# A change to a kernel

A Trainium2 kernel in Tile. Each change is traced through the code before it is run; then its result is given, and at the end why.

## The inputs

From the reference program:

~~~python
D_MODEL = 1024
BATCH = 1
SEQ = 512
DEPTH = 1
CONV_DIM = D_MODEL
CONV_KERNEL = 31
SSM_EXPAND = 2
SSM_DIM = SSM_EXPAND * D_MODEL
SSM_HEAD_DIM = 64
SSM_HEADS = SSM_DIM // SSM_HEAD_DIM
SSM_GROUPS = 4
SSM_STATE = 128
SSM_CONV = 4
SSM_CHUNK = 128
SSM_BC = 2 * SSM_GROUPS * SSM_STATE
FFN_DIM = 2816
FFN_CONV = 3
DN_ALPHA = (2 * DEPTH) ** 0.25
DN_BETA = (8 * DEPTH) ** -0.25
LN_EPS = 1e-5
RMS_EPS = 1e-5
IN_SIZES = (2 * CONV_DIM, SSM_DIM, SSM_DIM + SSM_BC, SSM_HEADS, D_MODEL, D_MODEL)
IN_DIM = sum(IN_SIZES)
DEPTH_2 = 2
N_META = 16
MIX_WIDTH = D_MODEL
ATTN_WIDTH = MIX_WIDTH // 2
CONV_WIDTH = MIX_WIDTH - ATTN_WIDTH
HEAD_DIM = 64
N_Q_HEADS = ATTN_WIDTH // HEAD_DIM
N_KV_HEADS = 2
GROUP = N_Q_HEADS // N_KV_HEADS
KV_WIDTH = N_KV_HEADS * HEAD_DIM
CONV_GROUPS = 8
CONV_K = 3
WINDOW = 128
BLOCK = 128
LEAD_PAD = BLOCK - N_META
ROPE_THETA = 500000.0
ROT_DIM = HEAD_DIM // 4
D_FF = 4 * D_MODEL
IN_WIDTH = ATTN_WIDTH + 2 * KV_WIDTH + 3 * CONV_WIDTH
def setup_inputs(seed=0):
    out = dict(first_inputs(seed))
    for name, value in second_inputs(seed + 1).items():
        if name != "x":
            out[name + "_2"] = value
    return out
def setup_inputs(seed=0):
    import zlib
    import numpy as np
    out = dict(_drawn_inputs(seed))
    spreads = {}
    factors = {'conv_dw_b': 4.177,
     'conv_ln_g': 3.74,
     'conv_ln_b': 7.72,
     'ssm_conv_b': 6.191,
     'ssm_d': 6.994,
     'ssm_norm_w': 3.715,
     'ffn_dw_b': 6.411,
     'sinks_2': 8.0}
    for name, (base, spread) in spreads.items():
        noise = np.random.default_rng([zlib.crc32(name.encode()), seed]).standard_normal(out[name].shape)
        drawn = base * np.exp(spread * noise) if base else spread * noise
        out[name] = __import__('jax').numpy.asarray(drawn.astype(out[name].dtype))
    for name, factor in factors.items():
        out[name] = (out[name] * factor).astype(out[name].dtype)
    return out
~~~

## The kernel

This version passes the check below. Parts that the changes do not touch are left out, as marked.

~~~python
from contextlib import ExitStack
import numpy as np
import concourse.bass as bass
import concourse.tile as tile
from concourse import mybir
from concourse._compat import with_exitstack
F32 = mybir.dt.float32
F32R = mybir.dt.float32r
BF16 = mybir.dt.bfloat16
I32 = mybir.dt.int32
AF = mybir.ActivationFunctionType
ALU = mybir.AluOpType
AX = mybir.AxisListType
PSUM = bass.MemoryType.PSUM
ALPHA = float(2.0 ** 0.25)
SHUF = list(range(8, 16)) + list(range(0, 8)) + list(range(16, 32))
VEC = [
    ("ln_in_g", 0, 8), ("ln_in_b", 0, 8), ("conv_dw_w", 0, 248), ("conv_dw_b", 0, 8),
    ("conv_ln_g", 0, 8), ("conv_ln_b", 0, 8), ("ssm_conv_w", 0, 96), ("ssm_conv_b", 0, 24),
    ("ssm_norm_w", 0, 16), ("ssm_d", 0, 16), ("ssm_dt_bias", 0, 1), ("ssm_a_log", 0, 1),
    ("ln1_g", 0, 8), ("ln1_b", 0, 8), ("ffn_dw_w", 0, 132), ("ffn_dw_b", 0, 44),
    ("ln2_g", 0, 8), ("ln2_b", 0, 8),
# ... lines 23 to 27 left out
VOFF = {}
NV = 0
# ... lines 30 to 32 left out
C_ID, C_ONE = 0, 128
C_COS, C_SIN = 256, 256 + 528
NC32 = 256 + 2 * 528
B_ID, B_SSD, B_ATT, B_SEL = 0, 128, 256, 512
# ... lines 37 to 39 left out
SEGX = [(16, 256, 128, 2), (272, 256, 128, 2)]
CH = 16
NBLK = 8 * 72 + 64 + 128 + 64 + 8 * 44 + 22 * 12 + 2 * (8 * 18 + 64 + 8 * 32 + 32 * 8 + 16 * 4)
NCHUNK = (NBLK + CH - 1) // CH
class Weights:
    def __init__(self, g, src, order):
        self.g, self.src, self.order = g, src, order
        self.raw, self.units, self.held = {}, {}, set()
        self.loaded = self.done = 0
    def hold(self, skip, n):
        u = (len(self.order) + 7) // 8 + skip
        assert u >= self.done, (u, self.done)
        self.held |= set(range(u, u + n))
    def load(self, parts):
        g, c = self.g, self.loaded
        self.loaded += 1
        r = self.raw[c] = g.wraw.tile([128, 2, 8, 128], F32, tag="raw", name="raw")
        src = self.src[c].rearrange("p (u k m) -> p u k m", u=2, k=8)
        n = 2 // parts
        for i in range(0, 2, n):
            g.dma(g.nc.sync, r[:, i:i + n], src[:, i:i + n])
            yield
    def _ahead(self, unit):
# ... lines 63 to 66 left out
        while self.done < min(2 * self.loaded, unit + (HAH if self.done in self.held else AHEAD)):
# ... lines 68 to 71 left out
            else:
                hi = g.whi.tile([128, 8, 128], F32R, tag="whi", name="whi")
                lo = g.wlo.tile([128, 8, 128], F32R, tag="wlo", name="wlo")
# ... lines 75 to 79 left out
    def take(self, desc):
        n = len(self.order)
        assert n < NBLK
        if n % 8 == 0:
            with self.g.tc.high_priority(offset=PRIO if n else P0):
                self._ahead(n // 8)
            self.units.pop(n // 8 - 1, None)
        self.order.append(desc)
        hi, lo = self.units[n // 8]
        return hi[:, n % 8], lo[:, n % 8]
# ... lines 90 to 92 left out
def block_kernel(ctx, tc, xin, meta, wst, wdt, vec, c32, c16, out, order):
# ... lines 94 to 96 left out
    pool = lambda n, b, **k: ctx.enter_context(tc.tile_pool(name=n, bufs=b, **k))
# ... lines 98 to 103 left out
    def A(name, dt=F32R):
        return new(pa, [128, 2, 528], dt, "A", name)
    def F(name, dt=F32):
        tag = FTAG.get(name, "Fe")
        return new(pfs[tag], [128, 528], dt, tag, name)
    turn = {"side": True, "pm": 0, "px": 0}
    def PM(name="pm"):
        turn["pm"] += 1
        z = not turn["side"] and turn["pm"] % 3 == 0
        return new(pz if z else pm, [128, 512], F32, "pz" if z else "pm", name)
    def PX(name="px"):
        turn["px"] += 1
        z = turn["side"] and turn["px"] % 2 == 0
        return new(pz if z else px, [128, 512], F32, "pz" if z else "px", name)
    def S(shape, name, dt=F32):
        return sm.tile(shape, dt, tag=name, name=name)
    DEP = mybir.DependencyInfo(mybir.DependencyClass.NoSync, mybir.DependencyReason.DATA)
    tags, taken, last_in = {}, set(), {}
    def new(pool_, shape, dt, tag, name):
        t = pool_.tile(shape, dt, tag=tag, name=name)
        tags[t.tensor.name] = tag
        return t
    def first(r, o):
        n = o.tensor.name
        if n in tags and n not in taken:
            taken.add(n)
            tag = tags[n]
            if tag in last_in:
                tc.add_manual_dep(r.ins, last_in[tag], DEP, reason="slot order")
            last_in[tag] = r.ins.name
        return r
    def tt(o, a, b, op):
        return first(nc.vector.tensor_tensor(o, a, b, op=op), o)
    def stt(o, a, c, b, op0, op1):
        return first(nc.vector.scalar_tensor_tensor(o, a, c, b, op0=op0, op1=op1), o)
    def ts(o, a, c, d, **k):
        return first(nc.vector.tensor_scalar(o, a, c, d, **k), o)
    def act(o, a, f, **k):
        return first(nc.scalar.activation(o, a, f, **k), o)
    def acopy(o, a):
        return first(nc.scalar.copy(o, a), o)
    def mmul(o, a, b, start, stop):
        r = first(nc.tensor.matmul(o, a, b, start=start, stop=stop), o)
        return r
    def transpose(o, a, i):
        return first(nc.tensor.transpose(o, a, i), o)
    def dma(q, o, a):
        return first(q.dma_start(o, a), o)
    def memset(o, v):
        return first(nc.vector.memset(o, v), o)
    g.dma = dma
    g.tt, g.act_copy, g.A = tt, acopy, A
    tasks = []
    def start(gen, every=0):
        t = [gen, every, every / 2]
        if every:
            tasks.append(t)
        else:
            finish(t)
        return t
    def finish(t):
        for _ in t[0]:
            pass
        if t in tasks:
            tasks.remove(t)
    def tick():
        for t in list(tasks):
            t[2] += 1
            while t[2] >= t[1]:
                t[2] -= t[1]
                if next(t[0], tasks) is tasks:
                    tasks.remove(t)
                    break
    cc = const.tile([128, C_COS], F32, tag="cc", name="cc")
    cb16 = const.tile([128, NC16], BF16, tag="cb16", name="cb16")
    vv = const.tile([128, NV], F32, tag="vv", name="vv")
# ... lines 180 to 192 left out
    ident, ones = (cc[:, o:o + 128] for o in (C_ID, C_ONE))
    identb = cb16[:, B_ID:B_ID + 128]
    mask_ssd = cb16[:, None, B_SSD:B_SSD + 128].to_broadcast([128, 4, 128])
    mask_att = cb16[:, B_ATT:B_ATT + 256]
    sel = cb16[:, B_SEL:B_SEL + 32]
    def V(name, i=0, l=0):
        o = VOFF[name, l] + i
        return vv[:, o:o + 1]
    mhalf = const.tile([128, 4], F32, tag="mhalf", name="mhalf")
    nc.vector.memset(mhalf, -0.5)
    def rsqrt(v, p, n):
        y = S([128, 4], "rs_y")[:p, :n]
        nc.gpsimd.tensor_tensor(y, v, mhalf[:p, :n], op=ALU.pow)
        return y
    def colsum(acc, tk, nt):
        ps = PX("pcs")
        with tc.high_priority(offset=-LATE):
            for j in range(nt):
                mmul(ps[:tk, j:j + 1], acc[:, j * tk:(j + 1) * tk], ones[:, 0:1], start=True,
                     stop=True)
        return ps[:tk, :nt]
    def meansq(acc, tk, nt, width, eps):
        ps = colsum(acc, tk, nt)
        v = S([128, 4], "msv")[:tk, :nt]
        if isinstance(eps, float):
            ts(v, ps, 1.0 / width, eps, op0=ALU.mult, op1=ALU.add)
        else:
            stt(v, ps, 1.0 / width, eps, op0=ALU.mult, op1=ALU.add)
        return v
    def rstd_bcast(acc, tk, nt, width, eps):
        v = meansq(acc, tk, nt, width, eps)
        r = rsqrt(v, tk, nt)
        ps = PX("pbc")
        with tc.high_priority(offset=-LATE2):
            for j in range(nt):
                mmul(ps[:, j * tk:(j + 1) * tk], r[:, j:j + 1].to_broadcast([tk, 128]),
                     ident[:tk, :tk], start=True, stop=True)
        return ps[:, 0:nt * tk]
    def split(dst, src):
        acopy(dst[0], src)
        tt(dst[1], src, dst[0].bitcast(F32), op=ALU.subtract)
    def gemm(acts, name, segs, mt, kt0=0):
        pss = [PM() for _ in segs]
        n = len(acts)
        for k in range(n):
            hi, lo = ws.take((name, kt0 + k, mt))
            for p, (c0, cn) in zip(pss, segs):
                mmul(p[:, :cn], hi, acts[k][:, 0, c0:c0 + cn], start=(k == 0), stop=False)
                mmul(p[:, :cn], hi, acts[k][:, 1, c0:c0 + cn], start=False, stop=False)
            for p, (c0, cn) in zip(pss, segs):
                mmul(p[:, :cn], lo, acts[k][:, 0, c0:c0 + cn], start=False, stop=(k == n - 1))
            tick()
        return [p[:, :cn] for p, (c0, cn) in zip(pss, segs)]
    def gemm_ko(acts, name, ms):
        pss = [PM() for _ in ms]
        for k, x in enumerate(acts):
            for m, p in zip(ms, pss):
                hi, lo = ws.take((name, k, m))
                mmul(p, hi, x[:, 0, 0:512], start=(k == 0), stop=False)
                mmul(p, hi, x[:, 1, 0:512], start=False, stop=False)
                mmul(p, lo, x[:, 0, 0:512], start=False, stop=(k == len(acts) - 1))
        return pss
    def gemm_ab(acts, name, ms, segs, evac, then=None, kt0=0, first=None, again=False, bank=False,
                ko=False):
        n = len(acts)
        blk, pss = {}, {}
        def part(m, si, ks):
            c0, cn = segs[si][:2]
            if bank:
                if m not in pss:
                    pss[m] = PM()
                p = pss[m][:, si * cn:(si + 1) * cn]
            else:
                if (m, si) not in pss:
                    pss[m, si] = PM()
                p = pss[m, si][:, :cn]
            for k in ks:
                if (m, k) not in blk or again:
                    blk[m, k] = ws.take((name, kt0 + k, m))
                hi, lo = blk[m, k]
                mmul(p, hi, acts[k][:, 0, c0:c0 + cn], start=(k == 0), stop=False)
                mmul(p, hi, acts[k][:, 1, c0:c0 + cn], start=False, stop=False)
                mmul(p, lo, acts[k][:, 0, c0:c0 + cn], start=False, stop=(k == n - 1))
                tick()
            if ks[-1] == n - 1:
                evac(m, si, pss[m] if bank else p)
        k0 = {}
        if first is not None:
            for m in ms[:first[0]]:
                part(m, 0, range(first[1]))
                k0[m] = first[1]
            first[2]()
        for si in range(2):
            if ko:
# ... lines 287 to 289 left out
            else:
                for m in ms:
                    part(m, si, range(0 if si else k0.get(m, 0), n))
            if si == 0 and then is not None:
                then()
    class Sum:
        def __init__(self, cn, late=0):
            self.late = late
            self.t, self.cn, self.n, self.prev = F("sum")[:, :cn], cn, 0, None
        def square(self, x):
            self.flush()
            if self.n == 0:
                act(self.t, x, AF.Square)
            else:
                self.prev = F("sq")[:, :self.cn]
                act(self.prev, x, AF.Square)
            self.n += 1
        def flush(self):
            if self.prev is not None:
                with tc.high_priority(offset=-self.late):
                    tt(self.t, self.t, self.prev, op=ALU.add)
                self.prev = None
            return self.t
    ALL = [(0, 512)]
    def layer_norm(tiles, seg, cb, acc=None):
        c0, cn, tk, nt = seg
        sl = slice(c0, c0 + cn)
        if acc is None:
            acc = F("lnacc")[:, :cn]
            tt(acc, tiles[0][:, sl], tiles[1][:, sl], op=ALU.add)
# ... lines 320 to 322 left out
        mu = PX("pmu")[:, :cn]
        mmul(mu, ones, acc, start=True, stop=True)
        sq = Sum(cn)
        for i in range(8):
            x = tiles[i][:, sl]
            stt(x, mu, -1.0 / 1024, x, op0=ALU.mult, op1=ALU.add)
            sq.square(x)
            yield
# ... lines 331 to 337 left out
    def run(gen):
        for _ in gen:
            pass
    hA = [A(f"h{i}") for i in range(8)]
    st = S([128, 4, 2, 6], "bst")
    mv = S([128, 4, 2], "bmv")
    lv = S([128, 4], "lnv")
    lr, nm = S([128, 4], "lnr"), S([128, 4], "lnm")
    zero4 = S([128, 4], "zero4")
    nc.vector.memset(zero4, 0.0)
    for q in range(4):
        with tc.high_priority(offset=STP * (5 - q)):
            for j in range(2):
                nc.vector.bn_stats(st[:, q, j, :], xr[q][:, j * 512:(j + 1) * 512])
            nc.vector.bn_aggr(mv[:, q, :], st[:, q].rearrange("p a b -> p (a b)"))
            o = slice(q, q + 1)
            ts(lv[:, o], mv[:, q, 1:2], 1e-5, None, op0=ALU.add)
            tc.keep_in_program_order(nc.gpsimd.tensor_tensor(lr[:, o], lv[:, o], mhalf[:, 0:1], op=ALU.pow))
            if q < 3:
                nc.gpsimd.tensor_tensor(nm[:, o], mv[:, q, 0:1], lr[:, o], op=ALU.mult)
                nc.gpsimd.tensor_tensor(nm[:, o], zero4[:, o], nm[:, o], op=ALU.subtract)
                act(xr[q], xr[q], AF.Identity, scale=lr[:, o], bias=nm[:, o])
            else:
                x0, x1 = (xr[q][:, j * 512:(j + 1) * 512] for j in range(2))
                ts(x0, x0, mv[:, q, 0:1], lr[:, o], op0=ALU.subtract, op1=ALU.mult)
                ts(x1, x1, mv[:, q, 0:1], lr[:, o], op0=ALU.subtract, op1=ALU.mult)
    xts = []
    for f in range(9):
        if f < 8:
            ps = PX("ptr")
            for q in range(4):
                transpose(ps[:, q * 128:(q + 1) * 128], xr[q][:, f * 128:(f + 1) * 128], ident)
            t = F("xt")[:, 0:512]
            act(t, ps, AF.Identity, scale=V("ln_in_g", f), bias=V("ln_in_b", f))
            xts.append(t)
        if f:
            h_ = hA[f - 1]
            if f % 2:
                first(nc.vector.tensor_copy(h_[:, 0, 0:512], xts[f - 1]), h_)
            else:
                acopy(h_[:, 0, 0:512], xts[f - 1])
            tt(h_[:, 1, 0:512], xts[f - 1], h_[:, 0, 0:512].bitcast(F32), op=ALU.subtract)
    for name, n in (("conv_dw_w", 248), ("conv_ln_g", 8), ("conv_ln_b", 8), ("ssm_conv_w", 96),
                    ("ssm_conv_b", 24), ("ffn_dw_w", 66), ("ffn_dw_b", 22)):
        o = VOFF[name, 0]
        ts(vv[:, o:o + n], vv[:, o:o + n], 0.5, None, op0=ALU.mult)
    vts, cts = {}, {}
    def conv31(i):
        v = vts[i]
        if i % 2 == 0:
            cts["t"] = A(f"c{i}", F32)
        c = cts[i] = cts["t"][:, i % 2, 0:512]
        act(c, v, AF.Identity, scale=V("conv_dw_w", i * 31 + 30), bias=V("conv_dw_b", i))
        with tc.high_priority(offset=-CONV):
            for j in range(29, -1, -1):
                s = 30 - j
                stt(c[:, s:], v[:, :512 - s], V("conv_dw_w", i * 31 + j), c[:, s:],
                    op0=ALU.mult, op1=ALU.add)
    def glu(i):
        if i == 0:
            pa_, pg_ = gemm_ko(hA, "w_in", (0, 8))
        else:
            pa_, = gemm(hA, "w_in", ALL, i)
            pg_, = gemm(hA, "w_in", ALL, 8 + i)
        if i % 2 == 0:
            vts["t"] = A(f"v{i}", F32)
        v = vts["t"][:, i % 2, 0:512]
        act(v, pg_, AF.Tanh, scale=0.5)
        stt(v, v, 1.0, pa_, op0=ALU.add, op1=ALU.mult)
        vts[i] = v
        conv31(i)
    DT = {}
    def time_steps():
        raw = A("wdt", F32).rearrange("p a b -> p (a b)")[:, 0:1024]
        dma(nc.scalar, raw, wdt)
        wh, wl = (A(f"wdt{j}").rearrange("p a b -> p (a b)")[:, 0:1024] for j in range(2))
        split((wh, wl), raw)
        ps = PM("pdt")
        for k in range(8):
            sl = slice(k * 128, (k + 1) * 128)
            mmul(ps, wh[:, sl], hA[k][:, 0, 0:512], start=(k == 0), stop=False)
            mmul(ps, wh[:, sl], hA[k][:, 1, 0:512], start=False, stop=False)
            mmul(ps, wl[:, sl], hA[k][:, 0, 0:512], start=False, stop=(k == 7))
        yield
        w = lambda name: F(name)[:, 0:128]
        x, e, u, s = w("dtx"), w("dte"), w("dtu"), w("dts")
        for c in range(4):
            q = slice(32 * c, 32 * c + 32)
            act(x[q], ps[q, c * 128:(c + 1) * 128], AF.Identity, bias=V("ssm_dt_bias")[q])
        stt(e, x, -1.0, x, op0=ALU.mult, op1=ALU.max)
        act(e, e, AF.Exp, scale=-1.0)
        ts(u, e, 2.0, None, op0=ALU.add)
        nc.vector.reciprocal(u, u)
        tt(s, e, u, op=ALU.mult)
        tt(e, s, s, op=ALU.mult)
        ts(u, e, 1.0 / 17, 1.0 / 15, op0=ALU.mult, op1=ALU.add)
        for n in (13, 11, 9, 7, 5, 3, 1):
            tt(u, u, e, op=ALU.mult)
            ts(u, u, 1.0 / n, None, op0=ALU.add)
        tt(u, u, s, op=ALU.mult)
        ts(x, x, 0.0, None, op0=ALU.max)
        stt(x, u, 2.0, x, op0=ALU.mult, op1=ALU.add)
        ah = S([128, 1], "ahead")
        act(ah, V("ssm_a_log"), AF.Exp)
        ts(s, x, ah, -1.0, op0=ALU.mult, op1=ALU.mult)
        memset(e, 0.0)
        nc.vector.tensor_tensor_scan(u, s, e, 0.0, op0=ALU.add, op1=ALU.add)
        yield
        tok = const.tile([128, 4, 4, 32], F32, tag="tok", name="tok")
        dtT, nacs, dtds, cd = (tok[:, i] for i in range(4))
        pt = PX("pdt2")
        transpose(pt[:, 0:128], x, ident)
        transpose(pt[:, 128:256], u, ident)
        pv = pt[:, 0:256].rearrange("p (i c h) -> p i c h", i=2, c=4)
        first(nc.vector.tensor_copy(dtT, pv[:, 0]), dtT)
        ts(nacs, pv[:, 1], -1.0, None, op0=ALU.mult)
        ahl = F("ahl", BF16)[:, 0:512]
        b16 = F("dtb", BF16)[:, 0:128]
        memset(ahl[96:128], 0.0)
        for p in range(3):
            for c in range(4):
                acopy(ahl[32 * p:32 * p + 32, c * 128:(c + 1) * 128], u[32 * c:32 * c + 32])
            if p < 2:
                acopy(b16, u)
                tt(u, u, b16, op=ALU.subtract)
        yield
        pl = PX("plast")
        mmul(pl[:, 0:128], ident[:, 127:128].to_broadcast([128, 128]), nacs.rearrange("p c h -> p (c h)"), start=True, stop=True)
        plv = pl[:, 0:128].rearrange("p (c h) -> p c h", c=4)
        act(cd, plv, AF.Exp, scale=-1.0)
        tt(dtds, nacs, plv, op=ALU.subtract)
        act(dtds, dtds, AF.Exp)
        tt(dtds, dtT, dtds, op=ALU.mult)
        DT["t"] = ahl, dtT, nacs, dtds, cd
    XG, YN = {}, {}
    def xbc_tile(m, dst):
        ps, = gemm(hA, "w_in", ALL, 32 + m)
        act(dst, ps, AF.Identity, scale=V("ssm_conv_w", m * 4 + 3), bias=V("ssm_conv_b", m))
        for j in (2, 1, 0):
            s = 3 - j
            stt(dst[:, s:], ps[:, :512 - s], V("ssm_conv_w", m * 4 + j), dst[:, s:],
                op0=ALU.mult, op1=ALU.add)
        th = F("th")[:, 0:512]
        act(th, dst, AF.Tanh)
        stt(dst, th, 1.0, dst, op0=ALU.add, op1=ALU.mult)
    def ssd_in(gr):
        bc = A(f"bc{gr}", F32)
        xbc_tile(16 + gr, bc[:, 0, 0:512])
        xbc_tile(20 + gr, bc[:, 1, 0:512])
        xs = [A(f"x{gr}_{j}", F32) for j in range(2)]
        for j in range(4):
            xbc_tile(4 * gr + j, xs[j // 2][:, j % 2, 0:512])
        XG[gr] = (bc, xs)
    def ssd_core(gr):
        ahl, dtT, nacs, dtds, cd = DT["t"]
        bc, xs_ = XG[gr]
        bT, cT = bc[:, 0, 0:512], bc[:, 1, 0:512]
        pcb = PX("pcb")
        for c in range(4):
            sl = slice(c * 128, (c + 1) * 128)
            mmul(pcb[:, sl], bT[:, sl], cT[:, sl], start=True, stop=True)
        cbs = F("cbs")[:, 0:512]
        acopy(cbs, pcb)
        pbt = PX("pbt")
        for c in range(3):
            transpose(pbt[:, c * 128:(c + 1) * 128], bT[:, c * 128:(c + 1) * 128], ident)
        btok = F("btok")[:, 0:384]
        acopy(btok, pbt[:, 0:384])
        pend = []
        def flush():
            while pend:
                pend.pop(0)()
        for hf in range(2):
            X = xs_[hf]
            h0 = 8 * gr + 4 * hf
            xt = A("xt", F32).rearrange("p a b -> p (a b)")[:, 0:1024].rearrange("p (c f) -> p c f", c=4)
            xd = A("xd", F32).rearrange("p a b -> p (a b)")[:, 0:768].rearrange("p (c f) -> p c f", c=3)
            pr = A("pr", F32).rearrange("p a b -> p (a b)")[:, 0:768].rearrange("p (c f) -> p c f", c=3)
            v4 = lambda ap: ap.rearrange("p c (h q) -> p c h q", h=4)
            for cp in range(2):
                pt = PX("ptx")
                for c in range(2):
                    for t in range(2):
                        cs = (2 * cp + c) * 128
                        transpose(pt[:, (2 * c + t) * 128:(2 * c + t + 1) * 128],
                                            X[:, t, cs:cs + 128], ident)
                pv = pt.rearrange("p (c h q) -> p c h q", c=2, h=4)
                bb = lambda a, n: a[:, 2 * cp:2 * cp + n, h0:h0 + 4, None].to_broadcast([128, n, 4, 64])
                tt(v4(xt[:, 2 * cp:2 * cp + 2]), pv, bb(dtT, 2), op=ALU.mult)
                n = 2 if cp == 0 else 1
                tt(v4(xd[:, 2 * cp:2 * cp + n]), pv[:, 0:n], bb(dtds, n), op=ALU.mult)
            yield
            flush()
            for c in range(3):
                ps = PX("pst")[:, 0:256]
                mmul(ps, btok[:, c * 128:(c + 1) * 128], xd[:, c, :], start=True, stop=True)
                if c == 0:
                    acopy(pr[:, 0, :], ps)
                else:
                    pq = pr[:, c, :].rearrange("p (h q) -> p h q", h=4)
                    tt(pq, pr[:, c - 1, :].rearrange("p (h q) -> p h q", h=4),
                       cd[:, c, h0:h0 + 4, None].to_broadcast([128, 4, 64]), op=ALU.mult)
                    tt(pr[:, c, :], pr[:, c, :], ps, op=ALU.add)
            yield
            for t in range(2):
                h = h0 + 2 * t
                pE = PX("pE")[:, 0:384]
                for r in range(2):
                    mmul(pE[64 * r:64 * r + 64], sel[:, h + r:h + r + 1].to_broadcast([128, 64]),
                         ahl[:, 128:512], start=True, stop=True)
                e = F("e")[:, 0:384]
                act(e, pE, AF.Exp)
                po = PX("po")[:, 0:384]
                for c in range(3):
                    mmul(po[:, c * 128:(c + 1) * 128], pr[:, c, 128 * t:128 * t + 128],
                         cT[:, (c + 1) * 128:(c + 2) * 128], start=True, stop=True)
                tt(e, e, po, op=ALU.mult)
                x_ = X[:, t, 0:512]
                d = V("ssm_d", 4 * gr + 2 * hf + t)
                stt(x_[:, 128:512], x_[:, 128:512], d, e, op0=ALU.mult, op1=ALU.add)
                act(x_[:, 0:128], x_[:, 0:128], AF.Copy, scale=d)
                decs = []
                for r in range(2):
                    pA = PX("pA")
                    mmul(pA, sel[:, h + r:h + r + 1].to_broadcast([128, 128]), ahl, start=True,
                         stop=False)
                    mmul(pA, identb, mask_ssd, start=False, stop=True)
                    dec = F("dec")[:, 0:512]
                    for c in range(4):
                        sl = slice(c * 128, (c + 1) * 128)
                        act(dec[:, sl], pA[:, sl], AF.Exp, bias=nacs[:, c, h + r:h + r + 1])
                    if r == 0:
                        flush()
                    tt(dec, dec, cbs, op=ALU.mult)
                    decs.append(dec)
                    if r == 0:
                        yield
                def products(t=t, decs=decs, xt=xt, x_=x_):
                    py = PX("py")
                    for c in range(4):
                        sl = slice(c * 128, (c + 1) * 128)
                        for r in range(2):
                            hc = 64 * (2 * t + r)
                            mmul(py[64 * r:64 * r + 64, sl], xt[:, c, hc:hc + 64], decs[r][:, sl],
                                 start=True, stop=True)
                    tt(x_, x_, py, op=ALU.add)
                pend.append(products)
                yield
        flush()
    def ssd_gate(gr):
        _, xs_ = XG.pop(gr)
        acc = F("zacc")[:, 0:512]
        for j in range(4):
            ps, = gemm(hA, "w_in", ALL, 16 + 4 * gr + j)
            y = xs_[j // 2][:, j % 2, 0:512]
            th = F("zth")[:, 0:512]
            act(th, ps, AF.Tanh, scale=0.5)
            stt(th, th, 1.0, ps, op0=ALU.add, op1=ALU.mult)
            stt(y, th, 0.5, y, op0=ALU.mult, op1=ALU.mult)
            if j == 0:
                act(acc, y, AF.Square)
# ... lines 599 to 603 left out
    def ssd_norm(gr, acc, xs_):
        r = rstd_bcast(acc, 128, 4, 512, 1e-5)
        for j in range(4):
            y = xs_[j // 2][:, j % 2, 0:512]
            stt(y, y, V("ssm_norm_w", 4 * gr + j), r, op0=ALU.mult, op1=ALU.mult)
            yn = A(f"yn{gr}_{j}")
            split((yn[:, 0, 0:512], yn[:, 1, 0:512]), y)
            YN[4 * gr + j] = yn
            yield
    CN = {}
    def conv_norm():
        def cb(i):
            x = cts[i]
            w = F("cw")[:, 0:512]
            act(w, x, AF.Identity, scale=V("conv_ln_g", i), bias=V("conv_ln_b", i))
            act(x, x, AF.Tanh, scale=V("conv_ln_g", i), bias=V("conv_ln_b", i))
            stt(x, x, 1.0, w, op0=ALU.add, op1=ALU.mult)
            CN[i] = A(f"cn{i}")
            split((CN[i][:, 0, 0:512], CN[i][:, 1, 0:512]), x)
            del cts[i]
        yield from layer_norm([cts[i] for i in range(8)], (0, 512, 128, 4), cb)
    gate = {}
    def gate_tile(which, m):
        pg, = gemm(hA, "w_in", ALL, 56 + 8 * which + m)
        if which == 1:
            t = F("gb")[:, 0:512]
        else:
            if m % 2 == 0:
                gate["t"] = A(f"ga{m}", F32)
            t = gate["t"][:, m % 2, 0:512]
        act(t, pg, AF.Tanh, scale=0.5)
        gate[which, m] = t
    part = {}
    def ssm_out(half, m):
        ps, = gemm([YN[8 * half + k] for k in range(8)], "w_ssm_out", ALL, m, kt0=8 * half)
        if half == 0:
            if m % 2 == 0:
                part["t"] = A(f"part{m}", F32)
            part[m] = part["t"][:, m % 2, 0:512]
            acopy(part[m], ps)
        else:
            t = gate.pop((1, m))
            tt(part[m], part[m], ps, op=ALU.add)
            stt(part[m], t, 1.0, part[m], op0=ALU.add, op1=ALU.mult)
    mix = []
    def conv_out(m):
        ps, = gemm([CN[k] for k in range(8)], "w_conv_out", ALL, m)
        t = gate.pop((0, m))
        stt(t, t, 1.0, ps, op0=ALU.add, op1=ALU.mult)
        tt(t, t, part[m], op=ALU.add)
        x = A(f"mix{m}")
        act(x[:, 0, 0:512], t, AF.Copy, scale=0.5)
        stt(x[:, 1, 0:512], t, 0.5, x[:, 0, 0:512].bitcast(F32), op0=ALU.mult, op1=ALU.subtract)
        mix.append(x)
    for i in range(8):
# ... lines 659 to 688 left out
    finish(n)
    turn["side"] = False
    t = start(conv_norm(), EV['cn'])
    for m in range(8):
# ... lines 693 to 699 left out
    RS = {}
    def residual(m, si, ps):
        if m % 2 == 0 and si == 0:
            RS["t"] = A(f"r{m}", F32)
        if si == 0:
            RS[m] = RS["t"][:, m % 2, :]
        c0, cn = SEG512[si][:2]
        r = RS[m][:, 16 + c0:16 + c0 + cn]
        s = hA[m].bitcast(F32)
        stt(r, s[:, 0, c0:c0 + cn], ALPHA, ps, op0=ALU.mult, op1=ALU.add)
        stt(r, s[:, 1, c0:c0 + cn], ALPHA, r, op0=ALU.mult, op1=ALU.add)
        if m == 0:
            RS["acc", si] = F("racc")[:, 0:256]
# ... lines 713 to 716 left out
    def x_seg(si):
        c0, cn, tk, nt = SEG512[si]
        return 16 + c0, cn, tk, nt
    def ln1(si):
        c0, cn, _, _ = SEG512[si]
        def cb(i):
            x = RS[i][:, 16 + c0:16 + c0 + cn]
            hi, lo = hA[i][:, 0, c0:c0 + cn], hA[i][:, 1, c0:c0 + cn]
            act(hi, x, AF.Identity, scale=V("ln1_g", i), bias=V("ln1_b", i))
            ts(x, x, V("ln1_g", i), V("ln1_b", i), op0=ALU.mult, op1=ALU.add)
            tt(lo, x, hi.bitcast(F32), op=ALU.subtract)
        yield from layer_norm([RS[i] for i in range(8)], x_seg(si), cb, RS["acc", si])
    ws.hold(8, 6)
    pend = []
    gemm_ab(mix, "w_o", range(8), SEG512, residual, lambda: pend.append(start(ln1(0), EV['ln1'])))
    pend.append(start(ln1(1)))
    def conv3(dst, ps, m):
        act(dst, ps, AF.Identity, scale=V("ffn_dw_w", m * 3 + 2), bias=V("ffn_dw_b", m))
        for j in (1, 0):
            s = 2 - j
            stt(dst[:, s:], ps[:, :512 - s], V("ffn_dw_w", m * 3 + j), dst[:, s:],
                op0=ALU.mult, op1=ALU.add)
    ff, cgs = [], {}
    def up_evac(m, si, ps):
        if si == 0:
            return
        if m < 22:
# ... lines 744 to 746 left out
            act(th, cg, AF.Tanh)
            stt(cg, th, 1.0, cg, op0=ALU.add, op1=ALU.mult)
        else:
            cv = F("cv")[:, 0:512]
# ... lines 751 to 759 left out
        ps, = gemm(hA, "w_ffn_up", ALL, m)
        up_evac(m, 1, ps)
    def pre_tile(i, nxt, sl, sq):
        gain, l, dst = nxt["gain"], nxt["layer"], nxt["acts"]
        x, hi, lo = h[i][:, sl], dst[i][:, 0, sl], dst[i][:, 1, sl]
        act(hi, x, AF.Copy, scale=V(gain, i, l))
        stt(lo, x, V(gain, i, l), hi.bitcast(F32), op0=ALU.mult, op1=ALU.subtract)
        sq.square(x)
    def pre_scale(sq, si, seg, nxt):
        c0, cn, tk, nt = seg
        sq.flush()
        yield
        if nxt["square"]:
            v = meansq(sq.t, tk, nt, 1024, 1e-6)
            nxt["eps", si] = S([128, 4], "eps")[:tk, :nt]
            stt(nxt["eps", si], v, 1e-6, v, op0=ALU.mult, op1=ALU.mult)
        else:
            acopy(nxt["rb"][:, c0:c0 + cn], rstd_bcast(sq.t, tk, nt, 1024, 1e-6))
# ... lines 778 to 780 left out
        sl = slice(seg[0], seg[0] + seg[1])
        sq = Sum(264, SUML)
        def cb(i):
            act(h[i][:, c0:c0 + cn], h[i][:, c0:c0 + cn], AF.Identity, scale=V("ln2_g", i),
                bias=V("ln2_b", i))
            if si == 0:
                dma(nc.sync, h[i][:, 0:16], meta[:, i * 16:(i + 1) * 16])
            pre_tile(i, pre, sl, sq)
# ... lines 789 to 792 left out
        sl = slice(c0, c0 + cn)
# ... lines 794 to 809 left out
        sl = slice(c0, c0 + cn)
# ... lines 811 to 904 left out
    def operand(gain, layer, square, acts):
        return {"gain": gain, "layer": layer, "square": square, "acts": acts[:8],
                "rb": None if square else F("rb")}
# ... lines 908 to 910 left out
        ps, = gemm(ff, "w_ffn_down", [(16, 512)], m)
        for si in range(2):
            residual(m, si, ps[:, 256 * si:256 * si + 256])
    def begin_ln2():
        h.extend(RS[i] for i in range(8))
        pend.append(start(ln2(0), EV['ln2']))
# ... lines 917 to 920 left out
    for l in range(2):
# ... lines 922 to 930 left out
        def qkv_tile(m):
            if m // 2 not in qkv_pair:
                qkv_pair[m // 2] = A("qkv", F32)
            return qkv_pair[m // 2][:, m % 2, :]
        def proj(dst, p, c0, cn):
            tt(dst[:, c0:c0 + cn], p, rb[:, c0:c0 + cn], op=ALU.mult)
        def rope(x, sl):
            sw = F("rsw")
            first(nc.vector.stream_shuffle(sw[:, sl], x[:, sl], SHUF), sw)
            tt(x[:, sl], x[:, sl], cos[:, sl], op=ALU.mult)
            tt(sw[:, sl], sw[:, sl], sin[:, sl], op=ALU.mult)
            tt(x[:, sl], x[:, sl], sw[:, sl], op=ALU.add)
        KV = {}
        def qkv_done(m):
            x = qkv.pop(m)
            if m == 4:
                rope(x, slice(0, 528))
                K = KV["k"] = A("k")
                split((K[:, 0, :], K[:, 1, :]), x)
            elif m == 5:
                vt = F("vt")[:, 0:512].rearrange("p (b d) -> p b d", b=4)
                vm = const.tile([16, 128], F32, tag="vm", name="vm")
                KV["v"] = vt, vm
                pt = PX("pvt")
                for b in range(4):
                    transpose(pt[:, b * 128:(b + 1) * 128], x[:, 16 + b * 128:144 + b * 128], ident)
                acopy(vt.rearrange("p b d -> p (b d)"), pt)
                pt = PX("pvm")
                transpose(pt[:16, 0:128], x[:, 0:16], ident)
                acopy(vm, pt[:16, 0:128])
            else:
                sl = slice(0 if l == 0 else 16, 528)
                rope(x, sl)
                q = A(f"q{m}")
                split((q[:, 0, sl], q[:, 1, sl]), x[:, sl])
                KV[m] = q
        wait = []
# ... lines 968 to 980 left out
        finish(pend.pop(0))
        gemm_ab(acts, w_in, (4, 5, 0, 1, 2, 3)[:WI], S528, qkv_evac, lambda: finish(pend.pop(0)), ko=KI)
        for m in (0, 1, 2, 3)[WI - 2:]:
            qkv[m] = qkv_tile(m)
# ... lines 985 to 990 left out
        norms = []
        turn["side"] = True
        att = start(attention(l, [KV[i] for i in range(4)], KV["k"], *KV["v"], yP,
                              lambda si: normed(ya, "attn_out_g", l, psegs[si], yn[0:4]), norms), EV['att'])
        cP = [A(f"yc{i}", F32) for i in range(2)]
        yc = [cP[i // 2][:, i % 2, :] for i in range(4)]
        sl = slice(one[0][0], 528)
        ws.hold(12, WO)
        for j in range(4):
# ... lines 1000 to 1004 left out
            y = yc[j]
            act(y, u, AF.Copy, scale=V("conv_w", j * 3 + 2, l))
            for k in (1, 0):
                s = 2 - k
                stt(y[:, s:], u[:, :528 - s], V("conv_w", j * 3 + k, l), y[:, s:],
                    op0=ALU.mult, op1=ALU.add)
            bg = F("cbg")
# ... lines 1012 to 1015 left out
        for t in norms:
            finish(t)
        turn["side"] = False
        oP = [A(f"o{i}", F32) for i in range(4)]
        o = [oP[i // 2][:, i % 2, :] for i in range(8)]
        sums = [Sum(psegs[si][1]) for si in range(2)]
        def out_evac(m, si, ps):
            c0, cn = gsegs[si]
            acopy(o[m][:, c0:c0 + cn], ps)
            sums[si].square(ps)
        pre = operand("mlp_pre_g", l, True, yn)
        ws.hold(8, UP)
        post = lambda si: pend.append(start(post_pre(o, sums, psegs, si, "mix_post_g", l, pre, lambda si: 1e-6),
                                            EV['post'] * (1 - si)))
        gemm_ab(yn, w_out, range(8), gsegs, out_evac, lambda: post(0),
                first=(FO, 4, lambda: [run(normed(yc, "conv_out_g", l, psegs[si], yn[4:8]))
                                     for si in range(2)]))
        post(1)
# ... lines 1034 to 1036 left out
        f = [fP[i // 2][:, i % 2, :] for i in range(8)]
        fsums = None
        for half in range(2):
            r2 = {}
            def up_evac2(m, si, ps, sg=gsegs):
                c0, cn = sg[si]
                if m not in r2:
                    r2[m] = A(f"r2_{m}")
                x = r2[m]
                t = F("relu")[:, :cn]
                act(t, ps, AF.Relu)
                act(x[:, 0, c0:c0 + cn], t, AF.Square)
                tt(t, t, t, op=ALU.mult)
                tt(x[:, 1, c0:c0 + cn], t, x[:, 0, c0:c0 + cn].bitcast(F32), op=ALU.subtract)
            ms = list(range(16 * half, 16 * half + 16))
            if half == 0:
                finish(pend.pop(0))
                gemm_ab(acts, w_up, ms[:UP], gsegs, up_evac2, lambda: finish(pend.pop(0)), ko=KO)
            for m in (ms[UP:] if half == 0 else ms):
                for si, p in enumerate(gemm(acts, w_up, one, m)):
                    up_evac2(m, si, p, one)
            ra = [r2[m] for m in ms]
            def down_evac(m, si, ps, sg=gsegs):
                c0, cn = sg[si]
                fm = f[m][:, c0:c0 + cn]
                if half == 0:
                    acopy(fm, ps)
                else:
                    tt(fm, fm, ps, op=ALU.add)
                    fsums[si].square(fm)
# ... lines 1067 to 1071 left out
            for m in range(4 if half else 8):
                for si, p in enumerate(gemm(ra, w_down, sg, m, kt0=16 * half)):
                    down_evac(m, si, p, sg)
        pre = operand("mix_pre_g", 1, False, ra) if l == 0 else None
        if l == 0:
            ws.hold(16, WI)
        post = lambda si: pend.append(start(post_pre(f, fsums, psegs, si, "mlp_post_g", l, pre,
                                                     lambda si: mlp["eps", si]),
                                            EV['post2'] * (1 - si)))
        gemm_ab(ra, w_down, range(4, 8), gsegs, down_evac, lambda: post(0), kt0=16, again=True)
        post(1)
    while pend:
        finish(pend.pop(0))
    assert len(order) == NBLK, (len(order), NBLK)
WI, UP, WO, FO, FU = 5, 4, 6, 6, 6
KO, KF, KI = 1, 0, 0
PRIO, P0, STP, CONV = 300, 10, 1000, 3000
SUML, LATE, LATE2 = 10, 40, 60
AHEAD, HAH, LAG, LAG2 = 1, 3, 1, 1
DTI = 1
EV = {"dt": 16, "core0": 6, "core1": 3, "core2": 7, "core3": 6, "cn": 4.5, "sn": 10, "att": 9,
      "ln1": 3, "ps": 4, "an": 4, "ln2": 0, "post": 5, "post2": 1.5}
NA, NW = 33, 2
NF = {"Fe": 4, "Fc": 4, "Fs": 6}
FTAG = {n: "Fc" for n in ("sum", "sq", "diag", "racc", "lnacc", "rb", "cw")}
FTAG.update({n: "Fs" for n in ("cbs", "btok", "e", "dec", "p", "pT", "vt", "ahl", "dtb")})
def _constants():
    import ml_dtypes
    c = np.zeros((128, NC32), np.float32)
    c[:, C_ID:C_ID + 128] = np.eye(128)
    c[:, C_ONE:C_ONE + 128] = 1.0
    pos = np.arange(528, dtype=np.float32)
    inv = np.power(np.float32(500000.0), -np.arange(0, 16, 2, dtype=np.float32) / np.float32(16))
    ang = (pos[:, None] * inv[None, :]).astype(np.float32)
    cos, sin = np.cos(ang).T, np.sin(ang).T
    c[:, C_COS:C_COS + 528] = 1.0
    for r in (0, 64):
        c[r:r + 8, C_COS:C_COS + 528] = cos
        c[r + 8:r + 16, C_COS:C_COS + 528] = cos
        c[r:r + 8, C_SIN:C_SIN + 528] = -sin
        c[r + 8:r + 16, C_SIN:C_SIN + 528] = sin
    b = np.zeros((128, NC16), np.float32)
    b[:, B_ID:B_ID + 128] = np.eye(128)
    s = np.arange(128)
    m = np.where(s[:, None] <= s[None, :], 0.0, -1e30)
    b[:, B_SSD:B_SSD + 128] = m
    for p in range(96):
        b[p, B_SEL + p % 32] = 1.0
    j = np.arange(256)
    m = np.where((j[None, :] <= s[:, None] + 128) & (j[None, :] > s[:, None]), 0.0, -1e30)
    b[:, B_ATT:B_ATT + 256] = m
    return c, b.astype(ml_dtypes.bfloat16)
_PERM = np.concatenate([np.r_[64 * i:64 * i + 64, 64 * (4 + i):64 * (4 + i) + 64] for i in range(4)])
def _vectors(inp):
    v = np.zeros((128, NV), np.float32)
    def put(name, l, a):
        v[:, VOFF[name, l]:VOFF[name, l] + a.shape[1]] = a
    cols = lambda a: a.reshape(-1, 128).T
    taps = lambda a: a.reshape(a.shape[0], -1, 128).transpose(2, 1, 0).reshape(128, -1)
    for n in ("ln_in_g", "ln_in_b"):
        put(n, 0, cols(inp[n]))
    for n in ("conv_dw_b", "conv_ln_g", "conv_ln_b", "ssm_conv_b", "ssm_norm_w", "ln1_g", "ln1_b",
              "ffn_dw_b", "ln2_g", "ln2_b"):
        put(n, 0, cols(inp[n][0]))
    for n in ("conv_dw_w", "ssm_conv_w", "ffn_dw_w"):
        put(n, 0, taps(inp[n][0]))
    put("ssm_d", 0, cols(np.repeat(inp["ssm_d"][0], 64)))
    for n in ("ssm_dt_bias", "ssm_a_log"):
        put(n, 0, np.tile(inp[n][0], 4)[:, None])
    for l in range(2):
        for n in ("mix_pre_g", "conv_out_g", "mix_post_g", "mlp_pre_g", "mlp_post_g"):
            put(n, l, cols(inp[n + "_2"][l]))
        put("attn_out_g", l, cols(inp["attn_out_g_2"][l][_PERM]))
        put("conv_w", l, taps(inp["conv_w_2"][l]))
        sk = inp["sinks_2"][l]
        put("sinks", l, np.broadcast_to(sk.reshape(2, 2, 2).transpose(1, 0, 2).reshape(1, 8), (128, 8)))
    return v
def _stream(inp, order):
    mats = {"w_conv_out": inp["w_conv_out"][0], "w_ssm_out": inp["w_ssm_out"][0],
            "w_o": inp["w_o"][0], "w_ffn_up": inp["w_ffn_up"][0], "w_ffn_down": inp["w_ffn_down"][0]}
    w = inp["w_in"][0]
    mats["w_in"] = np.concatenate([w[:, :7168], w[:, 7200:]], axis=1)
    for l in range(2):
        w = inp["w_in_2"][l]
        mats[f"w_in_2_{l}"] = np.concatenate([w[:, _PERM], w[:, 512:]], axis=1)
        w = inp["w_out_2"][l]
        mats[f"w_out_2_{l}"] = np.concatenate([w[_PERM], w[512:]], axis=0)
        mats[f"w_up_2_{l}"] = inp["w_up_2"][l]
        mats[f"w_down_2_{l}"] = inp["w_down_2"][l]
    st = np.zeros((NCHUNK, 128, CH, 128), np.float32)
    for n, (name, k, m) in enumerate(order):
        st[n // CH, :, n % CH, :] = mats[name][k * 128:(k + 1) * 128, m * 128:(m + 1) * 128]
    return st.reshape(NCHUNK, 128, CH * 128)
def _build():
    import concourse.bacc as _bacc
    nc = _bacc.Bacc("TRN2", target_bir_lowering=False, num_devices=1)
    shapes = [("xin", (512, 1024), F32), ("meta", (128, 128), F32), ("wst", (NCHUNK, 128, CH * 128), F32),
              ("wdt", (128, 1024), F32), ("vec", (128, NV), F32), ("c32", (128, NC32), F32),
              ("c16", (128, NC16), BF16)]
    args = [nc.dram_tensor(n, s, d, kind="ExternalInput").ap() for n, s, d in shapes]
    args.append(nc.dram_tensor("out", (8, 128, 512), F32, kind="ExternalOutput").ap())
    order = []
    with tile.TileContext(nc) as tc:
        block_kernel(tc, *args, order)
    return nc, order
def kernel(**inputs):
    from concourse.bass_utils import run_bass_kernel_spmd as _run
    inp = {k: np.asarray(v) for k, v in inputs.items()}
    nc, order = _build()
    c32, c16 = _constants()
    wd = inp["w_in"][0][:, 7168:7200].reshape(8, 128, 32).transpose(1, 0, 2)
    arrays = {
        "xin": np.ascontiguousarray(inp["x"][0]),
        "meta": np.ascontiguousarray(inp["meta_tokens_2"].T.reshape(8, 128, 16).transpose(1, 0, 2).reshape(128, 128)),
        "wst": _stream(inp, order),
        "wdt": np.ascontiguousarray(np.tile(wd, (1, 1, 4)).reshape(128, 1024)),
        "vec": _vectors(inp), "c32": c32, "c16": c16,
    }
    r = _run(nc, [arrays], core_ids=[0])
    o = r.results[0]["out"]
    return np.ascontiguousarray(o.transpose(2, 0, 1).reshape(1, 512, 1024))
~~~

## The check

Each version is built for the chip and then run in the instruction-level simulator with its race detector on. The run must end, and the outputs must be finite and agree with the reference within bounds. A version can fail by a data race, a semaphore race, a deadlock, NaN or inf, wrong values, a read of memory that it has not written, or a refusal by the build. The simulator fills memory that was never written with NaN and refuses most reads of bytes that still belong to an earlier tile. Tile gives a tile its slot at its first write; tiles of one tag take their slots in the order in which the code first writes them, while other ready work may be reordered; a deadlock over slots is found when the kernel is built. The race detector takes semaphore waits and drains, with what follows from them, as order. Queue order serves between TensorE's matmuls and transposes, except in the row-tile case below; on another engine it does not order a compute instruction's write after an earlier compute instruction's read, whatever the distance. It also counts as data races, when nothing orders them, two engines on one PSUM bank and 32-partition quadrant, reads included; two matmuls from different row tiles of one tiling mode into one bank and quadrant; and two Pool instructions in which different Q7 cores both read or both write the same 16 partitions, the cores being counted from each operand's start partition. A wait on an engine's compute instruction covers its earlier compute instructions. Most reads of SBUF or PSUM bytes last written under another tensor's name are refused, padding included.

## Change 1, to the kernel above

~~~diff
--- before.py
+++ after.py
@@ -408,22 +408,20 @@
         conv31(i)
     DT = {}
     def time_steps():
-        raw = A("wdt", F32).rearrange("p a b -> p (a b)")[:, 0:1024]
+        raw = A("wdt", F32)[:, 0, 0:256]
         dma(nc.scalar, raw, wdt)
-        wh, wl = (A(f"wdt{j}").rearrange("p a b -> p (a b)")[:, 0:1024] for j in range(2))
-        split((wh, wl), raw)
-        ps = PM("pdt")
+        ps = PM("pdt")[:, 0:128]
         for k in range(8):
-            sl = slice(k * 128, (k + 1) * 128)
-            mmul(ps, wh[:, sl], hA[k][:, 0, 0:512], start=(k == 0), stop=False)
-            mmul(ps, wh[:, sl], hA[k][:, 1, 0:512], start=False, stop=False)
-            mmul(ps, wl[:, sl], hA[k][:, 0, 0:512], start=False, stop=(k == 7))
+            sl = slice(k * 32, (k + 1) * 32)
+            for j in range(2):
+                for c in range(4):
+                    mmul(ps[32 * c:32 * c + 32], raw[:, sl],
+                         hA[k][:, j, c * 128:(c + 1) * 128].bitcast(F32),
+                         start=(k == 0 and j == 0), stop=(k == 7 and j == 1))
         yield
         w = lambda name: F(name)[:, 0:128]
         x, e, u, s = w("dtx"), w("dte"), w("dtu"), w("dts")
-        for c in range(4):
-            q = slice(32 * c, 32 * c + 32)
-            act(x[q], ps[q, c * 128:(c + 1) * 128], AF.Identity, bias=V("ssm_dt_bias")[q])
+        act(x, ps, AF.Identity, bias=V("ssm_dt_bias"))
         stt(e, x, -1.0, x, op0=ALU.mult, op1=ALU.max)
         act(e, e, AF.Exp, scale=-1.0)
         ts(u, e, 2.0, None, op0=ALU.add)
@@ -444,13 +442,13 @@
         nc.vector.tensor_tensor_scan(u, s, e, 0.0, op0=ALU.add, op1=ALU.add)
         yield
         tok = const.tile([128, 4, 4, 32], F32, tag="tok", name="tok")
-        dtT, nacs, dtds, cd = (tok[:, i] for i in range(4))
+        dtT, acs, dtds, cd = (tok[:, i] for i in range(4))
         pt = PX("pdt2")
         transpose(pt[:, 0:128], x, ident)
         transpose(pt[:, 128:256], u, ident)
         pv = pt[:, 0:256].rearrange("p (i c h) -> p i c h", i=2, c=4)
         first(nc.vector.tensor_copy(dtT, pv[:, 0]), dtT)
-        ts(nacs, pv[:, 1], -1.0, None, op0=ALU.mult)
+        first(nc.vector.tensor_copy(acs, pv[:, 1]), acs)
         ahl = F("ahl", BF16)[:, 0:512]
         b16 = F("dtb", BF16)[:, 0:128]
         memset(ahl[96:128], 0.0)
@@ -462,13 +460,13 @@
                 tt(u, u, b16, op=ALU.subtract)
         yield
         pl = PX("plast")
-        mmul(pl[:, 0:128], ident[:, 127:128].to_broadcast([128, 128]), nacs.rearrange("p c h -> p (c h)"), start=True, stop=True)
+        mmul(pl[:, 0:128], ident[:, 127:128].to_broadcast([128, 128]), acs.rearrange("p c h -> p (c h)"), start=True, stop=True)
         plv = pl[:, 0:128].rearrange("p (c h) -> p c h", c=4)
-        act(cd, plv, AF.Exp, scale=-1.0)
-        tt(dtds, nacs, plv, op=ALU.subtract)
+        act(cd, plv, AF.Exp)
+        tt(dtds, plv, acs, op=ALU.subtract)
         act(dtds, dtds, AF.Exp)
         tt(dtds, dtT, dtds, op=ALU.mult)
-        DT["t"] = ahl, dtT, nacs, dtds, cd
+        DT["t"] = ahl, dtT, acs, dtds, cd
     XG, YN = {}, {}
     def xbc_tile(m, dst):
         ps, = gemm(hA, "w_in", ALL, 32 + m)
@@ -489,7 +487,7 @@
             xbc_tile(4 * gr + j, xs[j // 2][:, j % 2, 0:512])
         XG[gr] = (bc, xs)
     def ssd_core(gr):
-        ahl, dtT, nacs, dtds, cd = DT["t"]
+        ahl, dtT, acs, dtds, cd = DT["t"]
         bc, xs_ = XG[gr]
         bT, cT = bc[:, 0, 0:512], bc[:, 1, 0:512]
         pcb = PX("pcb")
@@ -497,7 +495,8 @@
             sl = slice(c * 128, (c + 1) * 128)
             mmul(pcb[:, sl], bT[:, sl], cT[:, sl], start=True, stop=True)
         cbs = F("cbs")[:, 0:512]
-        acopy(cbs, pcb)
+        v3 = lambda t: t.rearrange("p (c s) -> p c s", c=4)
+        tt(v3(cbs), v3(pcb), mask_ssd, op=ALU.mult)
         pbt = PX("pbt")
         for c in range(3):
             transpose(pbt[:, c * 128:(c + 1) * 128], bT[:, c * 128:(c + 1) * 128], ident)
@@ -560,12 +559,12 @@
                 for r in range(2):
                     pA = PX("pA")
                     mmul(pA, sel[:, h + r:h + r + 1].to_broadcast([128, 128]), ahl, start=True,
-                         stop=False)
-                    mmul(pA, identb, mask_ssd, start=False, stop=True)
+                         stop=True)
                     dec = F("dec")[:, 0:512]
                     for c in range(4):
                         sl = slice(c * 128, (c + 1) * 128)
-                        act(dec[:, sl], pA[:, sl], AF.Exp, bias=nacs[:, c, h + r:h + r + 1])
+                        act(dec[:, sl], pA[:, sl], AF.Relu, scale=-1.0, bias=acs[:, c, h + r:h + r + 1])
+                    act(dec, dec, AF.Exp, scale=-1.0)
                     if r == 0:
                         flush()
                     tt(dec, dec, cbs, op=ALU.mult)
@@ -1113,7 +1112,7 @@
     b = np.zeros((128, NC16), np.float32)
     b[:, B_ID:B_ID + 128] = np.eye(128)
     s = np.arange(128)
-    m = np.where(s[:, None] <= s[None, :], 0.0, -1e30)
+    m = np.where(s[:, None] <= s[None, :], 1.0, 0.0)
     b[:, B_SSD:B_SSD + 128] = m
     for p in range(96):
         b[p, B_SEL + p % 32] = 1.0
@@ -1166,7 +1165,7 @@
     import concourse.bacc as _bacc
     nc = _bacc.Bacc("TRN2", target_bir_lowering=False, num_devices=1)
     shapes = [("xin", (512, 1024), F32), ("meta", (128, 128), F32), ("wst", (NCHUNK, 128, CH * 128), F32),
-              ("wdt", (128, 1024), F32), ("vec", (128, NV), F32), ("c32", (128, NC32), F32),
+              ("wdt", (128, 256), F32), ("vec", (128, NV), F32), ("c32", (128, NC32), F32),
               ("c16", (128, NC16), BF16)]
     args = [nc.dram_tensor(n, s, d, kind="ExternalInput").ap() for n, s, d in shapes]
     args.append(nc.dram_tensor("out", (8, 128, 512), F32, kind="ExternalOutput").ap())
@@ -1184,7 +1183,7 @@
         "xin": np.ascontiguousarray(inp["x"][0]),
         "meta": np.ascontiguousarray(inp["meta_tokens_2"].T.reshape(8, 128, 16).transpose(1, 0, 2).reshape(128, 128)),
         "wst": _stream(inp, order),
-        "wdt": np.ascontiguousarray(np.tile(wd, (1, 1, 4)).reshape(128, 1024)),
+        "wdt": np.ascontiguousarray(wd.reshape(128, 256)),
         "vec": _vectors(inp), "c32": c32, "c16": c16,
     }
     r = _run(nc, [arrays], core_ids=[0])
~~~

### Trace

1. Hunks in order.
 (a) `time_steps`: `raw` shrinks to `[128, 256]`; two "A" tiles (`wdt0`, `wdt1`) and the split go; `ps` becomes `[128, 128]` of one PM bank, filled by 8·2·4 = 64 matmuls into four 32-partition bands; one bias activation replaces four.
 (b) `nacs` becomes `acs`, with sign kept, by `tensor_copy`.
 (c) `plast`, `cd` and `dtds` are re-signed.
 (d) `ssd_core` unpacks `acs`; `cbs` becomes `pcb * mask_ssd` on VectorE.
 (e) `pA` loses the mask matmul; `dec` gets Relu per chunk and then one Exp in place.
 (f) The mask constant becomes 1/0.
 (g) `wdt` is declared `(128, 256)` and the host array is no longer tiled four times.

2. Layout of the small weight. `wd` is reshaped to (8,128,32) and transposed to (128,8,32), so `wd.reshape(128, 256)` puts block k in columns 32k to 32k+31. The code takes `slice(k * 32, (k + 1) * 32)`: k=0 gives 0:32, k=4 gives 128:160, k=7 gives 224:256. The DMA writes `A("wdt", F32)[:, 0, 0:256]`, the same 128×256 shape as the DRAM tensor, under the name read by the matmuls. Every byte read is written. Nothing reads columns past 256.

3. Matmul shapes. Is each operand legal? The stationary operand is `raw[:, sl]`, 128×32 F32; the moving operand is `hA[k][:, j, c*128:(c+1)*128].bitcast(F32)`, 128×128. The output is 32×128 at partition 32c, thus 0, 32, 64, 96. The TensorE page of the Trainium skill allows the output to start at any of these four, the start being the column tile. Both operands are plain F32, so the float32r case, for which the PSUM page says col_grp is forced to all columns, is not met. The kernel already runs F32 stationaries in a column band, `py[64 * r:64 * r + 64, sl]` from `xt`; the 32-wide band is smaller but follows the skill's rule directly.

4. Accumulation flags. With four groups open in one bank, does one group's start clear another's bits? `start=(k == 0 and j == 0)` fires once per c, at trips (0,0,0), (0,0,1), (0,0,2), (0,0,3). Per the PSUM page, `first_mm` clears the bank only on the quadrants written, so c=1's start touches partitions 32 to 63 and leaves c=0's bits. Trip (k=0, j=1, c=0) then finds its bits set and adds. A middle trip (3,1,2) adds in partitions 64 to 95. The last, (7,1,3), adds with stop. M=32 fills a quadrant exactly, so there are no inactive partitions. The four groups are independent.

5. Does the race rule catch these matmuls? K is 128 for all, so there is one row tile and different column tiles in different quadrants. The rule concerns different row tiles into one bank and quadrant; that does not occur. The ScalarE reader `act(x, ps, AF.Identity, ...)` is ordered after all writers by dependency tracking on `ps`.

6. Value of `ps`. Partition 32c+h, column t holds the sum over k and j of w·(hi+lo) at token 128c+t. The old code computed all 128 tiled rows and picked `ps[q, c*128:(c+1)*128]`; the result is the same. hi + lo restores the full activation, and the weight is now unsplit F32, so precision does not fall. The bias vector is `np.tile(inp[n][0], 4)`, four copies of 32, hence one full-height activation is right. All 128 columns of `x` are written on all 128 partitions.

7. Slots. "A" loses two short-lived tiles; `raw` now lives until its matmuls finish, as `wh` and `wl` did. Demand in the pool drops by two. `dma` still goes through `first`, so the "A" chain is intact. The number of `yield`s in the generator stays three. No new wait for a slot appears.

8. Sign of the decay. `s = -x*ah` and the scan makes `u` a running sum of non-positive values. `acs` is its transpose. The `plast` product selects row 127: out[m,n] = acs[127,n]. `act(cd, plv, AF.Exp)` is exp(last); the old `scale=-1.0` on a negated sum gave the same. `tt(dtds, plv, acs, op=ALU.subtract)` is last − acs[s]; the old nacs − (−last) equals it. Its inputs are one PSUM and one SBUF tensor, within the VectorE limit of one PSUM input.

9. `cbs`. `pcb` is [s, t] by chunk because `bT` is stationary. The mask is `s[:, None] <= s[None, :]`, partition s and column t, so causal entries keep 1.0. `mask_ssd` is a stride-0 view `[128, 4, 128]` of `cb16`, bf16 in SBUF, read beside PSUM F32; VectorE converts to fp32, and `tt(u, u, b16, ...)` already mixes these dtypes. `v3` gives `[128, 4, 128]` on `cbs` and `pcb`, the shape that `mask_ssd` already has. The first write moves from ScalarE to VectorE, and `tt` registers it through `first`, keeping the "Fs" order. 1.0 and 0.0 are exact in bf16.

10. `pA`. With the mask matmul gone, is the group closed? `start=True, stop=True` on one 128×512 matmul writes the whole bank. `ahl` rows 96 to 127 are zeroed, and `sel` sums three bf16 parts, so pA[s,t] = acs[t].

11. Exponent. Relu(−pA + acs[s]) = max(acs[s] − acs[t], 0). For t ≥ s the sums decrease, so the value passes unchanged and Exp with scale −1 gives exp(acs[t] − acs[s]). For t < s it clamps to 0, Exp gives 1, and the later multiply by `cbs` gives 0. Could 0·inf arise? The exponent is never above 0, so `dec` is at most 1. A rounding slip at t = s is of the size of the bf16 split residue only.

12. The in-place Exp. It reads all 512 columns of `dec`; the four Relu calls for c = 0..3 write 0:128 through 384:512. It is a ScalarE read after ScalarE writes, which queue order alone would not make safe; Tile tracks these writes and generates the semaphores, and nothing here is in `tile_critical`. The following `tt(dec, dec, cbs, ...)` waits on the Exp likewise. The Relu bias is a `[128, 1]` slice of `tok`, fully written by `tensor_copy`.

13. Stale names. Every printed `nacs` is replaced, and the printed uses of `mask_ssd` are `cbs` only. The left-out parts of `ssd_gate` and lines 659 to 688 cannot be read here; the printed `ssd_gate` takes nothing from `DT`. `B_ATT` keeps its additive mask, so `identb` with `mask_att` is unaffected.

14. Weighing. No fault was found. The riskiest new access is the set of F32 matmuls into `ps[32 * c:32 * c + 32]` with four open groups in one bank, closed by the `start=(k == 0 and j == 0)` line together with quadrant-wise clearing; a builder refusal of the band at 96 is the small remaining doubt. The algebra of decay and mask is preserved, and overflow is ruled out by Relu. The forecast is that the version passes.

Verdict before the run: it passes the check (chance of passing: 88 in 100).

### Result

The version passed the check. It also gave the right result on a Trainium2 chip.

## Why change 1 passed

A near version produced NaN or inf:

~~~text
NonfiniteError: dt.float32@pA_1554_set:[[512, 128], [1, 128]]_acted has 1412 nonfinite elements, 8.6181640625%
~~~

From that version to this one:

~~~diff
--- before.py
+++ after.py
@@ -443,5 +443,5 @@
         yield
         tok = const.tile([128, 4, 4, 32], F32, tag="tok", name="tok")
-        dtT, nacs, dtds, cd = (tok[:, i] for i in range(4))
+        dtT, acs, dtds, cd = (tok[:, i] for i in range(4))
         pt = PX("pdt2")
         transpose(pt[:, 0:128], x, ident)
@@ -449,5 +449,5 @@
         pv = pt[:, 0:256].rearrange("p (i c h) -> p i c h", i=2, c=4)
         first(nc.vector.tensor_copy(dtT, pv[:, 0]), dtT)
-        ts(nacs, pv[:, 1], -1.0, None, op0=ALU.mult)
+        first(nc.vector.tensor_copy(acs, pv[:, 1]), acs)
         ahl = F("ahl", BF16)[:, 0:512]
         b16 = F("dtb", BF16)[:, 0:128]
@@ -461,11 +461,11 @@
         yield
         pl = PX("plast")
-        mmul(pl[:, 0:128], ident[:, 127:128].to_broadcast([128, 128]), nacs.rearrange("p c h -> p (c h)"), start=True, stop=True)
+        mmul(pl[:, 0:128], ident[:, 127:128].to_broadcast([128, 128]), acs.rearrange("p c h -> p (c h)"), start=True, stop=True)
         plv = pl[:, 0:128].rearrange("p (c h) -> p c h", c=4)
-        act(cd, plv, AF.Exp, scale=-1.0)
-        tt(dtds, nacs, plv, op=ALU.subtract)
+        act(cd, plv, AF.Exp)
+        tt(dtds, plv, acs, op=ALU.subtract)
         act(dtds, dtds, AF.Exp)
         tt(dtds, dtT, dtds, op=ALU.mult)
-        DT["t"] = ahl, dtT, nacs, dtds, cd
+        DT["t"] = ahl, dtT, acs, dtds, cd
     XG, YN = {}, {}
     def xbc_tile(m, dst):
@@ -488,5 +488,5 @@
         XG[gr] = (bc, xs)
     def ssd_core(gr):
-        ahl, dtT, nacs, dtds, cd = DT["t"]
+        ahl, dtT, acs, dtds, cd = DT["t"]
         bc, xs_ = XG[gr]
         bT, cT = bc[:, 0, 0:512], bc[:, 1, 0:512]
@@ -564,8 +564,9 @@
                     for c in range(4):
                         sl = slice(c * 128, (c + 1) * 128)
-                        act(dec[:, sl], pA[:, sl], AF.Exp, bias=nacs[:, c, h + r:h + r + 1])
+                        act(dec[:, sl], pA[:, sl], AF.Relu, scale=-1.0, bias=acs[:, c, h + r:h + r + 1])
+                    act(dec, dec, AF.Exp, scale=-1.0)
                     if r == 0:
                         flush()
-                    stt(dec, dec, 1.0, cbs, op0=ALU.min, op1=ALU.mult)
+                    tt(dec, dec, cbs, op=ALU.mult)
                     decs.append(dec)
                     if r == 0:
~~~

The easiest place to break was the masked half of `dec`, where t < s. `pA[s,t]` holds acs[t], a falling running sum, so acs[t] − acs[s] is positive there. The earlier kernel added −1e30 through `mmul(pA, identb, mask_ssd, start=False, stop=True)` before the Exp; change 1 removes that.

The near version ran `act(dec[:, sl], pA[:, sl], AF.Exp, bias=nacs[:, c, h + r:h + r + 1])` on the unmasked sum and clamped only afterwards, in `stt(dec, dec, 1.0, cbs, op0=ALU.min, op1=ALU.mult)`. Its message names an activation of `pA` over 128 columns: 1412 of 128·128 = 16384 elements, 8.618 %, were nonfinite. The Exp result itself was refused, before the min. The rule is the check's: outputs must be finite, and its message shows an intermediate value being tested.

Here `AF.Relu, scale=-1.0, bias=acs[...]` clamps the exponent first: max(acs[s] − acs[t], 0). Then `act(dec, dec, AF.Exp, scale=-1.0)` yields at most 1, and the 0 in `cbs` removes t < s. Likely the min would have hidden the infinities on a chip; not run.

The trace in hindsight. Step 11 decided it: it found that the exponent is never above 0, so `dec` stays at or below 1, which is exactly what the near version lacked. Step 14 ranked the four-band matmuls as riskiest, but the run that failed broke in the exponent; the trace did close that place too. The pass settles the doubt about a build refusal of `ps[32 * c:32 * c + 32]` at partition 96, and the separate chip run gave the right result. Step 13's remark on `mask_att` rests on `attention`, which is left out.

To carry over. When an additive −1e30 mask before an Exp is replaced by a 0/1 multiply after it, check the sign of the exponent in the masked half: the clamp must come before the Exp, because this check refuses an infinite intermediate even if a later min would hide it.
